# A change to a kernel

A Trainium2 kernel in raw Bass. Each change is traced through the code before it is run; then its result is given, and at the end why.

## The inputs

From the reference program:

~~~python
D_MODEL = 2048
BATCH = 1
SEQ = 512
DEPTH = 1
D_MIX = D_MODEL
W_POOL = D_MIX // 4
W_CONV = D_MIX // 4
W_DSA = D_MIX // 4
W_NSA = D_MIX - W_POOL - W_CONV - W_DSA
HEAD_DIM = 128
POOL_WINDOWS = (2, 4, 8, 16)
N_POOL_GROUPS = len(POOL_WINDOWS)
POOL_GROUP = W_POOL // N_POOL_GROUPS
CONV_WIDTH = 31
DSA_HEADS = W_DSA // HEAD_DIM
IDX_HEADS = 8
IDX_DIM = 64
DSA_TOPK_MAX = 256
NSA_HEADS = W_NSA // HEAD_DIM
NSA_CMP_BLOCK = 32
NSA_CMP_STRIDE = 16
NSA_SEL_BLOCK = 64
NSA_SEL_TOPK = 16
NSA_WINDOW = 512
Q_BLOCK = 128
D_FF = ((8 * D_MODEL + 3 * 256 - 1) // (3 * 256)) * 256
DN_ALPHA = (2 * DEPTH) ** 0.25
DN_BETA = (8 * DEPTH) ** -0.25
ATTN_SCALE = HEAD_DIM ** -0.5
IDX_SCALE = (IDX_HEADS * IDX_DIM) ** -0.5
IN_SIZES = (
    W_POOL,
    W_CONV, W_CONV,
    W_DSA, HEAD_DIM, HEAD_DIM,
    IDX_HEADS * IDX_DIM, IDX_DIM, IDX_HEADS,
    W_NSA,
    HEAD_DIM, HEAD_DIM,
    HEAD_DIM, HEAD_DIM,
    HEAD_DIM, HEAD_DIM,
    NSA_HEADS * 3,
)
def setup_inputs(seed: int = 0) -> dict:
    key = jax.random.key(seed)
    ks = jax.random.split(key, 24)
    L = DEPTH
    def nrm(k, shape, scale):
        return jax.random.normal(k, shape, jnp.float32) * scale
    return {
        'x': nrm(ks[0], (BATCH, SEQ, D_MODEL), 1.0),
        'w_in': nrm(ks[1], (L, D_MODEL, D_IN), D_MODEL ** -0.5),
        'w_out': nrm(ks[2], (L, D_MIX, D_MODEL), D_MIX ** -0.5 * DN_BETA),
        'pool_w': nrm(ks[3], (L, N_POOL_GROUPS, POOL_GROUP, POOL_GROUP), POOL_GROUP ** -0.5),
        'pool_scale': 1.0 + nrm(ks[4], (L, W_POOL), 0.1),
        'conv_w': nrm(ks[5], (L, CONV_WIDTH, W_CONV), CONV_WIDTH ** -0.5),
        'conv_b': nrm(ks[6], (L, W_CONV), 0.02),
        'conv_ln_g': 1.0 + nrm(ks[7], (L, W_CONV), 0.05),
        'conv_ln_b': nrm(ks[8], (L, W_CONV), 0.02),
        'conv_pw_w': nrm(ks[9], (L, W_CONV, W_CONV), W_CONV ** -0.5),
        'conv_pw_b': nrm(ks[10], (L, W_CONV), 0.02),
        'cmp_pos_k': nrm(ks[11], (L, NSA_CMP_BLOCK, HEAD_DIM), 0.1),
        'cmp_pos_v': nrm(ks[12], (L, NSA_CMP_BLOCK, HEAD_DIM), 0.1),
        'cmp_k_w1': nrm(ks[13], (L, NSA_CMP_BLOCK * HEAD_DIM, HEAD_DIM), (NSA_CMP_BLOCK * HEAD_DIM) ** -0.5),
        'cmp_k_w2': nrm(ks[14], (L, HEAD_DIM, HEAD_DIM), HEAD_DIM ** -0.5),
        'cmp_v_w1': nrm(ks[15], (L, NSA_CMP_BLOCK * HEAD_DIM, HEAD_DIM), (NSA_CMP_BLOCK * HEAD_DIM) ** -0.5),
        'cmp_v_w2': nrm(ks[16], (L, HEAD_DIM, HEAD_DIM), HEAD_DIM ** -0.5),
        'ln1_g': 1.0 + nrm(ks[17], (L, D_MODEL), 0.05),
        'ln1_b': nrm(ks[18], (L, D_MODEL), 0.02),
        'ln2_g': 1.0 + nrm(ks[19], (L, D_MODEL), 0.05),
        'ln2_b': nrm(ks[20], (L, D_MODEL), 0.02),
        'w_gate_up': nrm(ks[21], (L, D_MODEL, 2 * D_FF), D_MODEL ** -0.5),
        'w_down': nrm(ks[22], (L, D_FF, D_MODEL), D_FF ** -0.5 * DN_BETA),
    }
def setup_inputs(seed=0):
    import zlib
    import numpy as np
    out = dict(_drawn_inputs(seed))
    spreads = {}
    factors = {'conv_b': 8.0,
     'conv_ln_g': 6.256,
     'conv_ln_b': 24.303,
     'conv_pw_b': 8.0,
     'cmp_pos_k': 8.0,
     'cmp_pos_v': 7.445,
     'cmp_k_w1': 4.116,
     'cmp_k_w2': 4.119,
     'ln1_b': 2.731,
     'ln2_b': 2.875,
     'pool_scale': 3.813}
    for name, (base, spread) in spreads.items():
        noise = np.random.default_rng([zlib.crc32(name.encode()), seed]).standard_normal(out[name].shape)
        drawn = base * np.exp(spread * noise) if base else spread * noise
        out[name] = jnp.asarray(drawn.astype(out[name].dtype))
    for name, factor in factors.items():
        out[name] = (out[name] * factor).astype(out[name].dtype)
    return out
~~~

## The kernel

This version passes the check below. Parts that the changes do not touch are left out, as marked.

~~~python
from collections import namedtuple
from contextlib import ExitStack
import numpy as np
import concourse.bass as bass
from concourse import mybir
F32 = mybir.dt.float32
F32R = mybir.dt.float32r
ALU = mybir.AluOpType
ACT = mybir.ActivationFunctionType
AX = mybir.AxisListType
P = 128
SEQ = 512
D_MODEL = 2048
KT = D_MODEL // P
TT = SEQ // P
# ... lines 16 to 20 left out
CMP_BLOCK, CMP_STRIDE = 32, 16
# ... lines 22 to 30 left out
SLAB = 2048
# ... lines 32 to 37 left out
N_IN = 33
N_OUT = 16
# ... lines 40 to 62 left out
X1_BANKS = [0, 1, 2, 3, 4, 5, 0, 1, 2, 3, 6, 7, 0, 1, 2, 3]
SEL_OFF = [None, 0, 2 * P, 5 * P]
MIX_ORDER = [0, 1, 4, 5, 6, 7, 2, 3] + list(range(8, 16))
MIX_BANKS = [4, 5, 6, 7, 4, 5, 6, 7]
GRAN = SLAB // 2
SHIFT = 8
HALF_TOKS = SEQ // 2
# ... lines 70 to 76 stand in the diff
    return Chunk(g * 4 + (c + 4 * ahead), g * PER_GROUP + (CHUNK_AT[c] + PER_GROUP * ahead), CHUNK_AT[c],
                 g * 32 + (16 * (1 + c // 2) + 32 * ahead), g * 128 + (16 * (1, 2, 3, 8)[c] + 128 * ahead), c % 2,
                 (c + 2) % 4, g * (4 * P) + (c + 2 + 4 * ahead) * P)
def head_of(u):
# ... lines 81 to 83 left out
def build(nc, x, x_t, w_in, w_out, pool_w, pool_scale, conv_w, conv_b, conv_ln_g, conv_ln_b, conv_pw_w,
          conv_pw_b, cmp_pos_k, cmp_pos_v, cmp_k_w1, cmp_k_w2, cmp_v_w1, cmp_v_w2, ln1_g, ln1_b,
          ln2_g, ln2_b, w_gate_up, w_down, out):
    with ExitStack() as ctx:
        def sb(name, shape, dt=F32, where=ctx):
            return where.enter_context(nc.sbuf_tensor(name, shape, dt))
        def sem(name):
            return ctx.enter_context(nc.semaphore(name))
        psum = ctx.enter_context(nc.psum_tensor("psum", [P, 8, SEQ], F32))
        eps = sb("eps", [P, 1])
        std = sb("std", [P, TT])
        w_room = sb("w_room", [P, 4 * SLAB + P + SHIFT], F32R)
        w_hi, w_lo = (w_room[:, SHIFT + at:SHIFT + at + 2 * SLAB].rearrange("p (s n) -> p s n", s=2)
                      for at in (0, 2 * SLAB + P))
        act = sb("act", [P, 2, KT, SEQ], F32R)
        act_hi, act_lo = act[:, 0, :, :], act[:, 1, :, :]
        raw = sb("raw", [P, 2, SLAB])
# ... lines 101 to 104 left out
        ident = sb("ident", [P, P])
# ... lines 106 to 129 left out
            cmp_m = sbm("cmp_m", [P, 16])
            cmp_r = sbm("cmp_r", [P, 16])
        feed = ExitStack()
        feed_ctx = ctx.enter_context(feed)
        acc = sb("acc", [P, TT, D_MODEL], F32, feed)
# ... lines 135 to 148 stand in the diff
        first_norm = ExitStack()
# ... lines 150 to 158 stand in the diff
        x_raw = proj[:, 0:KT, :]
        vec_nat = sel[0:VEC_ROWS, 0:SEQ]
        pos_nat = sel[0:2 * CMP_BLOCK, SEQ:SEQ + P]
        later = cmp_p[:, 0:P]
# ... lines 163 to 165 left out
        squares = relu_ring
        rstd_conv = proj[:, S_CONV + 3, :]
        tmp_a, tmp_b = blk[:, 0, 0:SEQ], blk[:, 0, SEQ:2 * SEQ]
        cmp_pre = proj[0:N_CMP, S_IKWG, 0:2 * P]
        cmp_pT = blk[0:N_CMP, :, :].rearrange("c a b -> c (a b)").rearrange("c (h s) -> c h s", h=HEADS)
        spare_1, spare_2 = ((x_room[:, at:at + SLAB], x_room[:, at + SLAB:at + 2 * SLAB])
                            for at in (SHIFT, SHIFT + 2 * SLAB))
        late = [(x_room[:, at:at + GRAN], x_room[:, at + GRAN:at + 2 * GRAN]) for at in range(0, 8 * GRAN, 2 * GRAN)]
        raw_slot = [raw[:, i // 2, (i % 2) * GRAN:(i % 2 + 1) * GRAN] for i in range(4)] + \
            [raw_c[:, i, :] for i in range(2)]
        def ring_hi(at):
            r = at % 4
            return w_room[:, r * GRAN:r * GRAN + GRAN]
        def ring_lo(at):
            r = at % 4
            return w_room[:, P + (4 + r) * GRAN:P + (4 + r) * GRAN + GRAN]
        def h_part(j, part):
            return (h01, h23)[j // 2][:, part, j % 2, :]
        kh = KT // 2
        s_hi = {"s1": xs_1[:, :, 0, :], "s2": xs_2[:, :, 0, :], "s4": xs_4[:, :, 0, :],
# ... lines 186 to 192 stand in the diff
        hid = temps[:, 3:5, :].rearrange("p a n -> p (a n)")
        r1 = [psum[:, 4 + i, 0:HALF_TOKS] for i in range(2)]
        r2, r3 = psum[:, 6, 0:HALF_TOKS], psum[:, 7, 0:HALF_TOKS]
        pt_flat = pt[:, :, :].rearrange("p a b -> p (a b)")
        aux_weights = {"v0": proj[:, S_IQ:S_IQ + 4, :].rearrange("p k s -> p (k s)"), "v1": raw[:, 1, :],
                       "pool": pt_flat[:, 0:SEQ], "pw": pt_flat[:, SEQ:SEQ + SLAB]}
# ... lines 199 to 204 left out
        slab_done = sem("slab_done")
# ... lines 206 to 267 left out
        tile_added = sem("tile_added")
        var_ready = sem("var_ready")
        std_done = sem("std_done")
        rstd_ready = sem("rstd_ready")
# ... lines 272 to 277 stand in the diff
        hid_ready = sem("hid_ready")
# ... lines 279 to 285 stand in the diff
        hi_ready = sem("hi_ready")
        lo_ready = sem("lo_ready")
        t_ready = sem("t_ready")
        gran_done = sem("gran_done")
# ... lines 290 to 315 left out
        N_AUX = 2
        FF0 = N_IN + N_OUT
# ... lines 318 to 320 left out
        def tile_ready(eng, group, slab, i):
            if i < TT - 1:
                eng.wait_ge(tile_done, group * (TT - 1) + (i + 1))
            else:
                eng.wait_ge(slab_done, slab + 1)
        block = ctx.enter_context(nc.Block())
        @block.sync
        def _(sp):
            def load(slot, src, shape_k):
                dst = raw[:, slot, 0:shape_k * (SLAB // shape_k)].rearrange("p (k n) -> p k n", k=shape_k)
                nc.sync.dma_start(dst, src).then_inc(raw_loaded[slot], 16)
# ... lines 332 to 334 left out
            def w_part(j):
                n, k0, k1 = W_PARTS[j]
                dst = raw[:, n, k0 * P:k1 * P].rearrange("p (k n) -> p k n", n=P)
                nc.sync.dma_start(dst, win[:, k0:k1, C_IQ + n * P:C_IQ + (n + 1) * P]).then_inc(part_loaded[j], 16)
# ... lines 339 to 345 left out
            for src, at, n in rows:
                nc.sync.dma_start(sel[at:at + n, 0:SEQ], src).then_inc(small_loaded, 16)
# ... lines 348 to 373 left out
            def aux_load(name, src, k):
                dst = aux_weights[name].rearrange("p (k n) -> p k n", k=k)
                nc.sync.dma_start(dst, src).then_inc(aux_loaded[name], 16)
# ... lines 377 to 393 left out
            nc.sync.dma_start(acc[:, :, :], x_dram).then_inc(resid_loaded, 16)
            nc.sync.dma_start(ln1_gain[:, :], ln1_g.to_broadcast([P, D_MODEL])).then_inc(ln_loaded, 16)
            nc.sync.dma_start(ln1_bias[:, :], ln1_b.to_broadcast([P, D_MODEL])).then_inc(ln_loaded, 16)
# ... lines 397 to 406 left out
            def block_load(slot, k_half, column):
                dst = raw_slot[slot].rearrange("p (k n) -> p k n", n=P)
                nc.sync.dma_start(dst, wgu[:, k_half * kh:(k_half + 1) * kh, column]).then_inc(block_loaded[slot], 16)
# ... lines 410 to 417 left out
            def load_down(slot, group, d):
                dst = raw_slot[slot].rearrange("p (k n) -> p k n", n=SEQ)
                n, half = d // 2, d % 2
# ... lines 421 to 428 left out
            sp.wait_ge(split_done, FF0 + 3)
            load_b11(2 * P, 0)
            load_b11(3 * P, 1)
            sp.wait_ge(split_done, FF0 + 4)
            load_b12(2 * P, 0)
            load_b12(3 * P, 1)
            with sp.Fori(0, FF_GROUPS - 1) as g:
                c2, c3, c4, c5 = (chunk_of(g, c) for c in range(4))
# ... lines 437 to 499 left out
            nc.sync.dma_start(ln2_gain[:, :], ln2_g.to_broadcast([P, D_MODEL])).then_inc(ln_loaded, 16)
            nc.sync.dma_start(ln2_bias[:, :], ln2_b.to_broadcast([P, D_MODEL])).then_inc(ln_loaded, 16)
            def store(i, ready, blocks):
                sp.wait_ge(y_ready[i], ready)
                cols = slice(blocks[0] * SEQ, (blocks[-1] + 1) * SEQ)
                nc.sync.dma_start(out_dram[:, i, cols], acc[:, i, cols]).then_inc(stored, 16)
# ... lines 506 to 511 left out
        def _(pool):
            nc.gpsimd.memset(ident[:, :], 0.0).then_inc(const_ready, 1)
# ... lines 514 to 516 left out
            def split(slot, loads, n, words=SLAB, dst=None, used=-1):
                hi, lo = dst or (w_hi[:, slot, 0:words], w_lo[:, slot, 0:words])
                pool.wait_ge(raw_loaded[slot], loads)
                if used == -1 and not (isinstance(n, int) and n < 2):
                    used = n - 1
                if not (isinstance(used, int) and used <= 0):
                    pool.wait_ge(slab_done, used)
                nc.gpsimd.sem_inc(split_begun, 1)
                nc.gpsimd.tensor_scalar(hi, raw[:, slot, 0:words], 1.0, 1.0, ALU.mult, ALU.mult)\
                    .then_inc(hi_done, 1)
                pool.wait_ge(hi_done, n + 1)
                nc.gpsimd.tensor_tensor(lo, raw[:, slot, 0:words], hi.bitcast(F32), ALU.subtract)\
                    .then_inc(split_done, 1)
# ... lines 530 to 557 left out
            odd = 16 * (N_IN // 2 + N_AUX // 2 - 1)
# ... lines 559 to 570 left out
            def split_piece(m, c):
                slot, cols = (m + 1) % 2, slice(c * SLAB // 4, (c + 1) * SLAB // 4)
                n_piece = 4 * m + c + 1
                if c == 0:
                    pool.wait_ge(raw_loaded[slot], (even, odd)[slot] + 16)
                    pool.wait_ge(slab_done, N_IN)
# ... lines 577 to 579 left out
                nc.gpsimd.tensor_tensor(w_lo[:, slot, cols], raw[:, slot, cols],
                                        w_hi[:, slot, cols].bitcast(F32), ALU.subtract).then_inc(piece_lo, 1)
# ... lines 582 to 591 left out
            def split_pairs(first, end):
                with pool.Fori(first, end) as c:
                    split(1, c * 16 + (odd + 16), 2 * c + N_IN)
                    split(0, c * 16 + (even + 16), 2 * c + (N_IN + 1))
            ff_pair = N_OUT // 2
            split_pairs(1, ff_pair - 2)
            split(1, odd + 16 * (ff_pair - 1), FF0 - 4)
            split(0, even + 16 * (ff_pair - 1), FF0 - 3, dst=spare_2, used=0)
            split(1, odd + 16 * ff_pair, FF0 - 2, dst=spare_1, used=0)
# ... lines 601 to 607 stand in the diff
            nc.gpsimd.tensor_tensor(acc[:, 0, :], acc[:, 0, :], ln2_gain[:, :], ALU.mult).then_inc(gained, 1)
            pool.wait_ge(gained, 1)
            nc.gpsimd.tensor_tensor(acc[:, 0, :], acc[:, 0, :], ln2_bias[:, :], ALU.add).then_inc(y_ready[0], 1)
        @block.tensor
        def _(pe):
            def passes(out_ap, stat_hi, stat_lo, mov_hi, mov_lo, first, last):
                nc.tensor.matmul(out_ap, stat_hi, mov_hi, start=first, stop=False)
                nc.tensor.matmul(out_ap, stat_hi, mov_lo, start=False, stop=False)
                return nc.tensor.matmul(out_ap, stat_lo, mov_hi, start=False, stop=last)
            pe.wait_ge(ident_ready, 1)
            for _ in range(24):
                nc.tensor.transpose(psum[:, 7, 0:P], ident[:, :], ident[:, :])
            def feature_slab(bank, slot, ready, m=P):
                pe.wait_ge(split_done, ready)
                for k in range(KT):
                    cols = slice(k * m, (k + 1) * m)
                    mm = passes(psum[0:m, bank, :], w_hi[:, slot, cols], w_lo[:, slot, cols],
                                act_hi[:, k, :], act_lo[:, k, :], k == 0, k == KT - 1)
                return mm
            def proj_slab(n, m=P, free=None):
# ... lines 628 to 630 left out
                feature_slab(parity, parity, n + 1, m).then_inc(slab_done, 1)
            def proj_pairs(first, count):
                with pe.Fori(0, count) as c:
                    for b in (1, 0):
                        pe.wait_ge(bank_free[b], c + ((first - 1) // 2 + (1 - b)))
                        feature_slab(b, b, 2 * c + (first + 2 - b)).then_inc(slab_done, 1)
            half_toks = SEQ // 2
            def part_slab(n, ks, done):
# ... lines 639 to 645 left out
                if ks[-1] == KT - 1:
                    mm.then_inc(slab_done, 1)
# ... lines 648 to 659 left out
            nc.tensor.transpose(psum[:, 7, 4 * VEC_ROWS:4 * VEC_ROWS + 2 * CMP_BLOCK], pos_nat,
                                ident[0:2 * CMP_BLOCK, 0:2 * CMP_BLOCK]).then_inc(vec_t, 1)
# ... lines 662 to 668 left out
            def logits(i):
                for h in range(IDX_HEADS):
# ... lines 671 to 673 left out
                    half = slice(64 * (h % 2), 64 * (h % 2) + 64)
# ... lines 675 to 716 left out
            def mix_product(m):
# ... lines 718 to 725 left out
                for c in range(4):
                    at = c * SEQ + (chunk - 4) * P
# ... lines 728 to 812 left out
            for g in range(TURN_LAG, N_TILES + WEIGH_LAG):
                i = g - (N_TILES + WEIGH_LAG - TT)
                if i >= 0:
# ... lines 816 to 821 left out
                    if i == TT - 1:
                        mm.then_inc(slab_done, 1)
# ... lines 824 to 840 left out
            for n in range(3):
                for part in range(1 if n == 0 else 0, 4):
# ... lines 843 to 846 left out
                    for i in range(TT):
# ... lines 848 to 850 left out
                        if i == TT - 1:
                            mm.then_inc(slab_done, 1)
                        elif part == 3:
                            mm.then_inc(tile_done, 1)
            pe.wait_ge(split_done, FF0 - 3)
# ... lines 856 to 858 left out
            mm.then_inc(slab_done, 1)
            def turn_x1(i):
                pe.wait_ge(x1_ready[i], 1)
                for q in range(4):
# ... lines 863 to 865 left out
                    elif e >= 6:
                        pe.wait_ge(x1_lo, e - 5)
                    elif e >= 4:
                        pe.wait_ge(tile_added, TILES0 + 12 + (e - 4) + 1)
                    for k in range(4):
                        mm = nc.tensor.transpose(psum[:, X1_BANKS[e], k * P:(k + 1) * P],
                                                 acc[:, i, (4 * q + k) * P:(4 * q + k + 1) * P], ident[:, :])
                    mm.then_inc(x1_t, 1)
            for i in range(TT):
                if i >= 2:
                    turn_x1(i - 2)
                parts = [(1, spare_2), (2, spare_1), (3, ring(FF0 - 3))]
                if i == TT - 1:
                    parts = parts[2:] + parts[:2]
                for e, (part, slab) in enumerate(parts):
                    if i == 0:
                        pe.wait_ge(split_done, FF0 - 3 + part)
                    mm = out_tile(3, part, i, slab, last=e == 2)
                    if i == TT - 1:
# ... lines 885 to 902 stand in the diff
                for v in range(2):
                    u = v if half == 0 else 1 - v
                    pe.wait_ge(split_done, FF0 + 1 + u)
                    for k in range(KT):
                        cols = slice(k * P, (k + 1) * P)
                        mm = passes(psum[:, 4 + u, toks], w_hi[:, 1 - u, cols], w_lo[:, 1 - u, cols],
# ... lines 909 to 926 stand in the diff
            early, after = slice(0, HALF_TOKS), slice(HALF_TOKS, SEQ)
            def product(ch, e, out_ap, mov_hi, mov_lo, opens):
                pe.wait_ge(lo_ready, ch.q + e + 1)
                stat_hi, stat_lo = ring_hi(ch.at + e), ring_lo(ch.at + e)
                for k in range(kh):
                    cols = slice(k * P, (k + 1) * P)
# ... lines 933 to 937 left out
                                          skip_group_check=not opens)
                mm.then_inc(gran_done, 1)
            def chunk(ch, first=False):
                pe.wait_ge(c11_done, ch.m + 1)
# ... lines 942 to 960 stand in the diff
                pe.wait_ge(p67_copied, ch.m + 1)
                product(ch, 6, r2, act_hi[:, kh:KT, after], act_lo[:, kh:KT, after], False)
            def down_products(i, k, stat, w_h, w_l, col):
                toks, cols, out_ap = slice(i * P, (i + 1) * P), slice(col * SEQ, (col + 1) * SEQ), psum[:, stat, :]
                nc.tensor.matmul(out_ap, h_part(k, 0)[:, toks], w_h[:, cols], start=k == 0, stop=False)
                nc.tensor.matmul(out_ap, h_part(k, 1)[:, toks], w_h[:, cols], start=False, stop=False)
                return nc.tensor.matmul(out_ap, h_part(k, 0)[:, toks], w_l[:, cols], start=False, stop=k == 3)
            def down(g, pieces, ahead=0):
                for d in pieces:
                    n, half = d // 2, d % 2
# ... lines 971 to 973 left out
                    for i in range(TT):
                        if half == 0:
                            pe.wait_ge(tile_added, g * 16 + (4 * n + TILES0 + 12 + i + 1 + 16 * ahead))
                        for k in (2 * half, 2 * half + 1):
# ... lines 978 to 980 left out
                        elif half == 1:
# ... lines 982 to 1023 left out
        def _(act):
            def part_high(n, k0, k1):
                at = slice(k0 * P, k1 * P)
                nc.scalar.copy(w_hi[:, n % 2, at], raw[:, n % 2, at]).then_inc(part_hi, 1)
            for kind, j in FIRST_LOADS:
# ... lines 1029 to 1031 left out
                else:
                    act.wait_ge(x_loaded[j], 16)
                    for k in range(*X_PARTS[j]):
                        nc.scalar.copy(act_hi[:, k, :], x_raw[:, k, :]).then_inc(xt_hi, 1)
            act.wait_ge(raw_loaded[0], 16)
            act.wait_ge(slab_done, 1)
            part_high(2, 0, kh)
            part_high(2, kh, KT)
            def copy_out(n, slot, scale=1.0, rows=P):
                act.wait_ge(slab_done, n + 1)
                nc.scalar.activation(proj[0:rows, slot, :], psum[0:rows, n % 2, :], ACT.Copy,
                                     scale=scale).then_inc(bank_free[n % 2], 1)
            def conv_gate(c):
                n = N_CONV + 2 * c
                act.wait_ge(slab_done, n + 1)
# ... lines 1047 to 1089 left out
            for v, slot in enumerate((S_DV, S_SV, S_WV)):
                act.wait_ge(v_t, v + 1)
                nc.scalar.copy(proj[:, slot, :], psum[:, 4 + v, :]).then_inc(v_nat, 1)
            for kv in range(2):
                act.wait_ge(aux_used, 2 * kv + 2)
                nc.scalar.copy(cmp_pre[:, kv * P:(kv + 1) * P], psum[0:N_CMP, kv, 0:P]).then_inc(cmp_pre_ready, 1)
# ... lines 1096 to 1134 left out
            def turned(g):
# ... lines 1136 to 1139 left out
                dst = pt[:, u % 2, :].rearrange("p (b s) -> p b s", s=P)[:, i:i + 3 * i + 1:3, :]
                nc.scalar.copy(dst, psum[:, 4 + g % 2, 0:(i + 1) * P].rearrange("p (b s) -> p b s", s=P))\
                    .then_inc(pt_ready, 1)
            def head_out(u):
                if closes_head(u):
                    o = head_of(u)
                    act.wait_ge(pv_done, u + 1)
                    nc.scalar.copy(act_hi[:, MIX_ORDER[8 + o], :], psum[:, 6 + o % 2, :]).then_inc(mix_hi, 1)
# ... lines 1148 to 1154 left out
            def deviation(i, half):
                act.wait_ge(var_ready, TT * half + i + 1)
                nc.scalar.activation(std[:, i:i + 1], moments[:, i, 1:2], ACT.Sqrt, bias=eps[:, :])\
                    .then_inc(std_done, 1)
            def x1_high(i):
                for q in range(4):
                    e = 4 * i + q
# ... lines 1162 to 1167 stand in the diff
                x1_high(i - 1)
            x1_high(TT - 1)
            def gate(j):
                act.wait_ge(slab_done, FF0 + 2 + j)
                if j == 1:
# ... lines 1173 to 1183 stand in the diff
                nc.scalar.copy(ring_hi(at), src).then_inc(hi_ready, 1)
            def chunk_high(ch, e):
                if e == 0:
                    act.wait_ge(block_loaded[2 + ch.par], ch.k1)
                elif e in (1, 2):
                    act.wait_ge(t_ready, ch.m * 4 + e)
                elif e == 3:
                    act.wait_ge(block_loaded[4], ch.k2)
                elif e == 4:
                    act.wait_ge(t_ready, ch.m * 4 + 3)
                elif e == 5:
                    act.wait_ge(block_loaded[5], ch.k2)
                else:
                    act.wait_ge(t_ready, ch.m * 4 + 4)
                high(ch.at + e, raw_slot[(2 + ch.par, 2 + ch.par, 2 + ch.par, 4, ch.par, 5, 2 + ch.par)[e]])
# ... lines 1199 to 1201 left out
            def tail_high(d):
# ... lines 1203 to 1206 left out
                else:
                    nc.scalar.copy(late[d - 4][0], raw_slot[slot]).then_inc(hi_ready, 1)
# ... lines 1209 to 1211 left out
            def early_high(h, ready):
                act.wait_ge(h1_ready, ready)
                nc.scalar.copy(h_part(h, 0)[:, 0:HALF_TOKS], p6_temp).then_inc(hid_hi, 1)
            def after_high(h, ready):
                act.wait_ge(h2_ready, ready)
                nc.scalar.copy(h_part(h, 0)[:, HALF_TOKS:SEQ], p67_temp).then_inc(hid_hi, 1)
            def chunk(ch, following, earlier=None, held=False):
                act.wait_ge(gran_done, ch.q + 1)
                nc.scalar.copy(p1_temp[ch.par], r1[ch.par]).then_inc(p1_copied, 1)
# ... lines 1221 to 1224 left out
                nc.scalar.copy(p5_temp, r3).then_inc(p5_copied, 1)
# ... lines 1226 to 1228 left out
                nc.scalar.copy(p6_temp, r2).then_inc(p6_copied, 1)
                chunk_high(ch, 6)
# ... lines 1231 to 1234 left out
                nc.scalar.copy(p67_temp, r2).then_inc(p67_copied, 1)
# ... lines 1236 to 1246 left out
            def down(g, held, following):
                for d in range(8):
                    act.wait_ge(gran_done, g * PER_GROUP + (DOWN_AT + d + 1))
                    if d < 4:
                        down_high(g, d + 4)
                    else:
# ... lines 1253 to 1275 stand in the diff
            act.wait_ge(h2_ready, 1)
            nc.scalar.copy(h_part(1, 0)[:, 0:HALF_TOKS], p6_temp).then_inc(hid_hi, 1)
            s_high_parts(3)
            with act.Fori(0, FF_GROUPS - 1) as g:
                c2, c3, c4, c5 = (chunk_of(g, c) for c in range(4))
                chunk(c2, lambda e: chunk_high(c3, e), earlier=1)
                chunk(c3, lambda e: chunk_high(c4, e), earlier=2)
                chunk(c4, lambda d: down_high(g, d), earlier=3, held=True)
                down(g, c4, lambda e: chunk_high(c5, e))
                chunk(c5, lambda e: chunk_high(chunk_of(g, 0, 1), e))
            last = FF_GROUPS - 1
            c42, c43 = chunk_of(last, 0), chunk_of(last, 1)
            chunk(c42, lambda e: chunk_high(c43, e), earlier=1)
            chunk(c43, tail_pair, earlier=2)
            after_high(3, FF_CHUNKS - 1)
            for i in range(TT):
                deviation(i, 1)
                if i == 0:
                    act.wait_ge(rstd_ready, TT + i + 1)
                    nc.scalar.activation(acc[:, i, :], acc[:, i, :], ACT.Identity, bias=shift[:, i:i + 1],
                                         scale=rstd[:, i:i + 1]).then_inc(normal_done, 1)
        @block.vector
        def _(ve):
# ... lines 1299 to 1303 left out
            def part_low(n, k0, k1, count):
                at = slice(k0 * P, k1 * P)
                ve.wait_ge(part_hi, count)
                nc.vector.tensor_tensor(w_lo[:, n % 2, at], raw[:, n % 2, at], w_hi[:, n % 2, at].bitcast(F32),
                                        ALU.subtract).then_inc(part_lo, 1)
            for kind, j in FIRST_LOADS:
                if kind == "w":
                    part_low(*W_PARTS[j], j + 1)
                else:
                    for k in range(*X_PARTS[j]):
                        ve.wait_ge(xt_hi, k + 1)
                        nc.vector.tensor_tensor(act_lo[:, k, :], x_raw[:, k, :], act_hi[:, k, :].bitcast(F32),
                                                ALU.subtract).then_inc(xt_lo, 1)
# ... lines 1317 to 1325 left out
            def conv_value(c):
                n = N_CONV + 2 * c + 1
                copied(ve, n - 1)
                ve.wait_ge(slab_done, n + 1)
# ... lines 1330 to 1339 left out
            for i in range(1, TT):
# ... lines 1341 to 1343 left out
                for h in range(IDX_HEADS):
# ... lines 1345 to 1347 left out
                    if h > 0:
                        ve.wait_ge(relu_used, e)
                        nc.vector.scalar_tensor_tensor(out=score, in0=relu_ring[:, e % 6, 0:w], scalar=weight,
                                                       in1=score, op0=ALU.mult, op1=ALU.add).then_inc(relu_used, 1)
# ... lines 1352 to 1363 left out
            for c in range(4):
# ... lines 1365 to 1378 left out
                nc.vector.scalar_tensor_tensor(out=proj[:, CONV_OUT[c], :], in0=h_in, scalar=vecs[:, c, tap:tap + 1],
                                               in1=y, op0=ALU.mult, op1=ALU.add).then_inc(conv_out, 1)
            for g in range(4):
# ... lines 1382 to 1386 left out
                for s in range(g + 1):
                    step, dst = 2 ** s, bufs[s % 2]
# ... lines 1389 to 1402 left out
            nc.vector.tensor_tensor(tmp_a, tmp_a, proj[:, CONV_OUT[3], :], ALU.add).then_inc(channel_sum, 1)
            ve.wait_ge(mean_done, 1)
            for c in range(4):
                y = proj[:, CONV_OUT[c], :]
                nc.vector.tensor_tensor(y, y, psum[:, 2, :], ALU.subtract).then_inc(centred, 1)
# ... lines 1408 to 1415 left out
            for kv, slot in enumerate((S_CK, S_CV)):
                copied(ve, SLAB_OF[slot])
                src = proj[:, slot, :].rearrange("p (c b) -> p b c", b=CMP_STRIDE)
                dst = blk[:, kv, :].rearrange("p (l c) -> p l c", c=CMP_BLOCK)
                for a in range(2):
                    rows = slice(CMP_STRIDE * a, CMP_STRIDE * (a + 1))
                    at = pos[:, kv * CMP_BLOCK + CMP_STRIDE * a:kv * CMP_BLOCK + CMP_STRIDE * (a + 1)]
                    nc.vector.tensor_tensor(dst[:, rows, 0:N_CMP], src[:, :, a:a + N_CMP],
                                            at.unsqueeze(2).to_broadcast([P, CMP_STRIDE, N_CMP]),
                                            ALU.add).then_inc(blk_ready, 1)
# ... lines 1426 to 1524 left out
            def add_out(n, i):
                cols = acc[:, i, n * SEQ:(n + 1) * SEQ]
                tile_ready(ve, n, N_IN + 4 * n + 3, i)
                nc.vector.scalar_tensor_tensor(out=cols, in0=cols, scalar=ALPHA, in1=psum[:, 4 * (n % 2) + i, :],
                                               op0=ALU.mult, op1=ALU.add).then_inc(tile_added, 1)
                ve.wait_ge(tile_added, TILES0 + 4 * n + i + 1)
                link(nc.vector.bn_stats(stats[:, i, n, :], cols))
            def add_down(g, n, i):
# ... lines 1533 to 1537 left out
                nc.vector.tensor_tensor(cols, cols, psum[:, i, :], ALU.add).then_inc(tile_added, 1)
            def add_tail(i, n, bank, tiles, count):
                cols = acc[:, i, n * SEQ:(n + 1) * SEQ]
                ve.wait_ge(tail_tile, tiles)
                nc.vector.tensor_tensor(cols, cols, psum[:, bank, :], ALU.add).then_inc(tile_added, 1)
# ... lines 1543 to 1547 left out
            def rstd_of(i, half):
                ve.wait_ge(std_done, TT * half + i + 1)
# ... lines 1550 to 1553 left out
            def centre(i, cols, count, half):
                ve.wait_ge(var_ready, count)
                y = acc[:, i, cols]
                link(nc.vector.scalar_tensor_tensor(out=y, in0=y, scalar=moments[:, i, 0:1],
                                                    in1=gains[half][:, cols], op0=ALU.subtract, op1=ALU.mult))
            def scale_and_shift(i, cols, count, done, half):
                ve.wait_ge(rstd_ready, count)
                y = acc[:, i, cols]
                nc.vector.scalar_tensor_tensor(out=y, in0=y, scalar=rstd[:, i:i + 1], in1=biases[half][:, cols],
                                               op0=ALU.mult, op1=ALU.add).then_inc(done[i], 1)
            def x1_split(i):
# ... lines 1565 to 1571 stand in the diff
            ve.wait_ge(resid_loaded, 16)
            for n in range(3):
                for i in range(TT):
                    add_out(n, i)
            ve.wait_ge(ln_loaded, 32)
            for i in range(TT):
                add_out(3, i)
                moments_of(i)
                centre(i, slice(0, D_MODEL), i + 1, 0)
                rstd_of(i, 0)
                scale_and_shift(i, slice(0, D_MODEL), i + 1, x1_ready, 0)
# ... lines 1583 to 1603 stand in the diff
            def chunk_low(ch, e):
                b11, b12, b22, b21 = raw_slot[2 + ch.par], raw_slot[ch.par], raw_slot[4], raw_slot[5]
                low(ch.q + e, ring_hi(ch.at + e), ring_lo(ch.at + e), (b11, b11, b11, b22, b12, b21, b11)[e])
                if e == 0:
                    ve.wait_ge(block_loaded[ch.par], ch.k1)
                    nc.vector.tensor_tensor(b11, b12, b11, ALU.subtract).then_inc(t_ready, 1)
                elif e == 1:
                    ve.wait_ge(block_loaded[4], ch.k2)
                    nc.vector.tensor_tensor(b11, b22, b11, ALU.subtract).then_inc(t_ready, 1)
                    nc.vector.tensor_tensor(b12, b22, b12, ALU.subtract).then_inc(t_ready, 1)
                elif e == 2:
                    ve.wait_ge(block_loaded[5], ch.k2)
                    nc.vector.tensor_tensor(b11, b21, b11, ALU.subtract).then_inc(t_ready, 1)
# ... lines 1617 to 1619 left out
            def tail_low(d):
                hi, lo = ring_hi(CHUNK_AT[1] + 7 + d), ring_lo(CHUNK_AT[1] + 7 + d)
                ve.wait_ge(hi_ready, first_tail + 2 * d + 1)
                nc.vector.tensor_tensor(lo, raw_slot[TAIL_SLOTS[d][0]], hi.bitcast(F32), ALU.subtract)\
                    .then_inc(lo_ready, 1)
            def late_piece(piece):
                ve.wait_ge(hi_ready, first_tail + 2 * piece + 2)
                nc.vector.tensor_tensor(late[piece][1], raw_slot[TAIL_SLOTS[4 + piece][0]],
                                        late[piece][0].bitcast(F32), ALU.subtract).then_inc(late_low, 1)
            def early_low(h, count):
                ve.wait_ge(hid_hi, count)
                nc.vector.tensor_tensor(h_part(h, 1)[:, 0:HALF_TOKS], p6_temp,
                                        h_part(h, 0)[:, 0:HALF_TOKS].bitcast(F32), ALU.subtract).then_inc(hid_lo, 1)
            def after_low(h, count):
                ve.wait_ge(hid_hi, count)
                nc.vector.tensor_tensor(h_part(h, 1)[:, HALF_TOKS:SEQ], p67_temp,
                                        h_part(h, 0)[:, HALF_TOKS:SEQ].bitcast(F32), ALU.subtract).then_inc(hid_lo, 1)
            def chunk(ch, following, earlier=None, held=False):
# ... lines 1638 to 1644 left out
                nc.vector.tensor_tensor(p6_temp, p6_temp, p1, ALU.add).then_inc(p16_ready, 1)
# ... lines 1646 to 1648 left out
                nc.vector.tensor_tensor(p6_temp, r3, p6_temp, ALU.add).then_inc(c12_done, 1)
                following(0)
                ve.wait_ge(p67_copied, ch.m + 1)
                nc.vector.tensor_tensor(p67_temp, p67_temp, p1, ALU.add).then_inc(p167_ready, 1)
                ve.wait_ge(p5_copied, ch.m + 1)
                ve.wait_ge(p167_ready, ch.m + 1)
                nc.vector.tensor_tensor(p67_temp, p67_temp, p5_temp, ALU.add).then_inc(c22_ready, 1)
# ... lines 1656 to 1661 left out
                nc.vector.tensor_tensor(p1, r2, p1, ALU.add).then_inc(c21_done, 1)
# ... lines 1663 to 1668 left out
            def down(g, held, following):
                ve.wait_ge(scaled, TT)
                for d in range(8):
                    if d % 2 == 1:
                        for i in range(TT):
                            add_down(g, d // 2, i)
                    if d < 4:
                        down_low(g, d + 4)
                    else:
# ... lines 1678 to 1698 stand in the diff
            chunk_low(c2, 1)
            ve.wait_ge(slab_done, FF0 + 4)
            ve.wait_ge(silu_done, 2)
            ve.wait_ge(hid_lo, 2)
            nc.vector.tensor_tensor(hid, psum[:, 7, :], silu_g, ALU.mult).then_inc(h2_ready, 1)
# ... lines 1704 to 1706 left out
            chunk_low(c2, 2)
            chunk_low(c2, 3)
            s_low_parts(3)
            early_low(1, 3)
            with ve.Fori(0, FF_GROUPS - 1) as g:
                c2, c3, c4, c5 = (chunk_of(g, c) for c in range(4))
                chunk(c2, lambda e: chunk_low(c3, e), earlier=1)
# ... lines 1714 to 1716 left out
                chunk(c5, lambda e: chunk_low(chunk_of(g, 0, 1), e))
            last = FF_GROUPS - 1
            c42, c43 = chunk_of(last, 0), chunk_of(last, 1)
# ... lines 1720 to 1763 left out
~~~

## The check

Each version is built for the chip and then run in the instruction-level simulator with its race detector on. The run must end, and the outputs must be finite and agree with the reference within bounds. A version can fail by a data race, a semaphore race, a deadlock, NaN or inf, wrong values, a read of memory that it has not written, or a refusal by the build. The simulator fills memory that was never written with NaN and refuses most reads of bytes that still belong to an earlier tile. The race detector takes semaphore waits and drains, with what follows from them, as order. Queue order serves between TensorE's matmuls and transposes, except in the row-tile case below; on another engine it does not order a compute instruction's write after an earlier compute instruction's read, whatever the distance. It also counts as data races, when nothing orders them, two engines on one PSUM bank and 32-partition quadrant, reads included; two matmuls from different row tiles of one tiling mode into one bank and quadrant; and two Pool instructions in which different Q7 cores both read or both write the same 16 partitions, the cores being counted from each operand's start partition. A wait on an engine's compute instruction covers its earlier compute instructions. Most reads of SBUF or PSUM bytes last written under another tensor's name are refused, padding included.

## Change 1, to the kernel above

~~~diff
--- before.py
+++ after.py
@@ -70,7 +70,7 @@
 CHUNK_AT = (0, 7, 14, 29)
 DOWN_AT = 21
 PER_GROUP = 36
-S_ORDER = ("s1", "s2", "s4", "s3")
+S_ORDER = ("s2", "s4", "s1", "s3")
 TAIL_SLOTS = ((0, 22), (2, 22), (4, 83), (5, 83), (1, 22), (3, 22), (0, 23), (2, 23))
 Chunk = namedtuple("Chunk", "m q at k1 k2 par h col")
 def chunk_of(g, c, ahead=0):
@@ -135,14 +135,15 @@
         raw_c = sb("raw_c", [P, 2, GRAN], F32, feed)
         temps = sb("temps", [P, 5, HALF_TOKS], F32, feed)
         h01 = sb("h01", [P, 2, 2, SEQ], F32R, feed)
-        s_scope = ExitStack()
-        with s_scope:
-            s_nat = sb("s_nat", [P, 2, GRAN], F32, s_scope)
+        s1_scope = ExitStack()
+        with s1_scope:
+            s1 = sb("s1", [P, KT // 2, HALF_TOKS], F32, s1_scope)
         h23 = sb("h23", [P, 2, 2, SEQ], F32R, feed)
-        s2_scope = ExitStack()
-        with s2_scope:
-            below_s2 = sb("below_s2", [P, 2 * SLAB + SHIFT], F32, s2_scope)
-            s2_nat = sb("s2_nat", [P, 2, GRAN], F32, s2_scope)
+        a2_scope = ExitStack()
+        with a2_scope:
+            below_a2 = sb("below_a2", [P, 2 * SLAB + SHIFT], F32, a2_scope)
+            a21 = sb("a21", [P, KT // 2, HALF_TOKS], F32, a2_scope)
+            a22 = sb("a22", [P, KT // 2, HALF_TOKS], F32, a2_scope)
         x_room = sb("x_room", [P, 4 * SLAB + SHIFT], F32R, feed)
         xs_1, xs_2 = (x_room[:, SHIFT + at:SHIFT + at + 2 * SLAB].rearrange("p (k a n) -> p k a n", a=2, n=HALF_TOKS)
                       for at in (0, 2 * SLAB))
@@ -150,9 +151,16 @@
         with first_norm:
             ln1_gain = sb("ln1_gain", [P, D_MODEL], F32, first_norm)
             ln1_bias = sb("ln1_bias", [P, D_MODEL], F32, first_norm)
+        s2_scope = ExitStack()
+        with s2_scope:
+            s2 = sb("s2", [P, KT // 2, HALF_TOKS], F32, s2_scope)
         s4_scope = ExitStack()
         with s4_scope:
             xs_4 = sb("xs_4", [P, KT // 2, 2, HALF_TOKS], F32R, s4_scope)
+        a1_scope = ExitStack()
+        with a1_scope:
+            a11 = sb("a11", [P, KT // 2, HALF_TOKS], F32, a1_scope)
+            a12 = sb("a12", [P, KT // 2, HALF_TOKS], F32, a1_scope)
         ln2_gain = sb("ln2_gain", [P, D_MODEL], F32, feed)
         ln2_bias = sb("ln2_bias", [P, D_MODEL], F32, feed)
         gains, biases = (ln1_gain, ln2_gain), (ln1_bias, ln2_bias)
@@ -186,7 +194,7 @@
                 "s3": act_hi[:, 0:kh, HALF_TOKS:SEQ]}
         s_lo_part = {"s1": xs_1[:, :, 1, :], "s2": xs_2[:, :, 1, :], "s4": xs_4[:, :, 1, :],
                      "s3": act_lo[:, 0:kh, HALF_TOKS:SEQ]}
-        s_source = {"s1": s_nat, "s2": s2_nat, "s4": s_nat, "s3": s_nat}
+        s_source = {"s1": s1, "s2": s2, "s4": a12, "s3": a11}
         p1_temp = [temps[:, i, :] for i in range(2)]
         p5_temp, p6_temp, p67_temp = (temps[:, i, :] for i in (2, 3, 4))
         silu_g = temps[:, 1:3, :].rearrange("p a n -> p (a n)")
@@ -272,6 +280,7 @@
         x1_ready = [sem(f"x1_ready{i}") for i in range(TT)]
         x1_t = sem("x1_t")
         x1_hi = sem("x1_hi")
+        x1_kept = sem("x1_kept")
         x1_lo = sem("x1_lo")
         scaled = sem("scaled")
         silu_done = sem("silu_done")
@@ -279,7 +288,6 @@
         hid_hi = sem("hid_hi")
         hid_lo = sem("hid_lo")
         s_natural = sem("s_natural")
-        s_t = sem("s_t")
         s_high = sem("s_high")
         s_low = sem("s_low")
         block_loaded = [sem(f"block_loaded{i}") for i in range(6)]
@@ -601,7 +609,8 @@
             split(0, even + 16 * ff_pair, FF0 - 1, used=FF0 - 4)
             split(1, odd + 16 * (ff_pair + 1), FF0, used=FF0 - 3)
             split(0, even + 16 * (ff_pair + 1), FF0 + 1, used=FF0 - 2)
-            split(1, odd + 16 * (ff_pair + 2), FF0 + 2, dst=(w_hi[:, 0, :], w_lo[:, 0, :]))
+            pool.wait_ge(x1_ready[TT - 1], 1)
+            split(1, odd + 16 * (ff_pair + 2), FF0 + 2, dst=spare_1, used=FF0)
             split(0, even + 16 * (ff_pair + 2), FF0 + 3, dst=(w_hi[:, 1, :], w_lo[:, 1, :]))
             pool.wait_ge(ln_loaded, 64)
             pool.wait_ge(normal_done, 1)
@@ -885,18 +894,6 @@
                         mm.then_inc(slab_done, 1)
                     elif e == 2:
                         mm.then_inc(tile_done, 1)
-            def turn_s(e):
-                source = s_source[S_ORDER[e]]
-                for t in range(2):
-                    pe.wait_ge(s_natural, 2 * e + t + 1)
-                    for q in range(2):
-                        b = 2 * t + q
-                        if e > 0:
-                            pe.wait_ge(s_low, 4 * (e - 1) + b + 1)
-                        for k in range(4):
-                            mm = nc.tensor.transpose(psum[:, b, k * P:(k + 1) * P],
-                                                     source[:, t, (4 * q + k) * P:(4 * q + k + 1) * P], ident[:, :])
-                        mm.then_inc(s_t, 1)
             for half in range(2):
                 pe.wait_ge(x1_lo, 8 * half + 8)
                 toks = slice(half * half_toks, (half + 1) * half_toks)
@@ -909,18 +906,16 @@
                                     act_hi[:, k, toks], act_lo[:, k, toks], k == 0, k == KT - 1)
                         if half == 0 and (v, k) in ((0, 1), (1, KT // 2 - 1)):
                             turn_x1(2 + v)
-                        if half == 1 and v == 1 and k == KT // 2 - 1:
-                            turn_s(0)
                     if half == 1:
                         mm.then_inc(slab_done, 1)
+            pe.wait_ge(x1_kept, 4 * TT)
             for u in range(2):
                 pe.wait_ge(split_done, FF0 + 3 + u)
+                slab_hi, slab_lo = spare_1 if u == 0 else (w_hi[:, 1, :], w_lo[:, 1, :])
                 for k in range(KT):
                     cols = slice(k * P, (k + 1) * P)
-                    mm = passes(psum[:, 6 + u, :], w_hi[:, u, cols], w_lo[:, u, cols],
+                    mm = passes(psum[:, 6 + u, :], slab_hi[:, cols], slab_lo[:, cols],
                                 act_hi[:, k, :], act_lo[:, k, :], k == 0, k == KT - 1)
-                    if (u, k) in ((0, 1), (0, 12), (1, 3)):
-                        turn_s({(0, 1): 1, (0, 12): 2, (1, 3): 3}[u, k])
                 mm.then_inc(slab_done, 1)
             pe.wait_ge(hid_ready, 1)
             nc.tensor.sem_inc(c11_done, 2)
@@ -942,19 +937,19 @@
                 product(ch, 0, r1[ch.par], act_hi[:, 0:kh, early], act_lo[:, 0:kh, early], True)
                 pe.wait_ge(c12_done, ch.m + 1)
                 if first:
-                    pe.wait_ge(s_low, 4)
+                    pe.wait_ge(s_low, 6)
                 product(ch, 1, r3, s_hi["s1"], s_lo_part["s1"], True)
                 pe.wait_ge(c21_done, ch.m + 1)
                 if first:
-                    pe.wait_ge(s_low, 8)
+                    pe.wait_ge(s_low, 6)
                 product(ch, 2, r2, s_hi["s2"], s_lo_part["s2"], True)
                 pe.wait_ge(p5_copied, ch.m + 1)
                 if first:
-                    pe.wait_ge(s_low, 12)
+                    pe.wait_ge(s_low, 6)
                 product(ch, 3, r3, s_hi["s4"], s_lo_part["s4"], False)
                 pe.wait_ge(p6_copied, ch.m + 1)
                 if first:
-                    pe.wait_ge(s_low, 16)
+                    pe.wait_ge(s_low, 8)
                 product(ch, 4, r2, s_hi["s3"], s_lo_part["s3"], False)
                 pe.wait_ge(p1_copied, ch.m + 1)
                 product(ch, 5, r1[ch.par], act_hi[:, kh:KT, early], act_lo[:, kh:KT, early], False)
@@ -1162,6 +1157,13 @@
                     act.wait_ge(x1_t, e + 1)
                     nc.scalar.copy(act_hi[:, 4 * q:4 * q + 4, i * P:(i + 1) * P],
                                    psum[:, X1_BANKS[e], :].rearrange("p (k s) -> p k s", k=4)).then_inc(x1_hi, 1)
+                for q in range(4):
+                    kept = ((a11, a12), (a21, a22))[i // 2][q // 2]
+                    if i == TT - 1:
+                        act.wait_ge(x1_lo, 4 * i + q + 1)
+                    nc.scalar.copy(kept[:, 4 * (q % 2):4 * (q % 2) + 4, (i % 2) * P:(i % 2 + 1) * P],
+                                   psum[:, X1_BANKS[4 * i + q], :].rearrange("p (k s) -> p k s", k=4))\
+                        .then_inc(x1_kept, 1)
             deviation(0, 0)
             for i in range(1, TT):
                 deviation(i, 0)
@@ -1173,11 +1175,17 @@
                     act.wait_ge(hid_ready, 1)
                 nc.scalar.activation(silu_g, psum[:, 4 + 2 * j, :], ACT.Silu).then_inc(silu_done, 1)
             def s_high_parts(e):
-                for b in range(4):
-                    t, q = b // 2, b % 2
-                    act.wait_ge(s_t, 4 * e + b + 1)
-                    nc.scalar.copy(s_hi[S_ORDER[e]][:, 4 * q:4 * q + 4, t * P:(t + 1) * P],
-                                   psum[:, b, :].rearrange("p (k s) -> p k s", k=4)).then_inc(s_high, 1)
+                name = S_ORDER[e]
+                if name == "s2":
+                    act.wait_ge(s_natural, 6)
+                elif name == "s4":
+                    act.wait_ge(s_natural, 8)
+                    act.wait_ge(s_low, 2)
+                elif name == "s1":
+                    act.wait_ge(slab_done, FF0 + 3)
+                for t in range(2):
+                    ks = slice(4 * t, 4 * t + 4)
+                    nc.scalar.copy(s_hi[name][:, ks, :], s_source[name][:, ks, :]).then_inc(s_high, 1)
             def residual(i):
                 nc.scalar.mul(acc[:, i, :], acc[:, i, :], ALPHA).then_inc(scaled, 1)
             def high(at, src):
@@ -1253,23 +1261,18 @@
                         following(d - 4)
                 early_high(held.h, held.m + 1)
                 after_high(held.h, held.m + 2)
+            s_high_parts(0)
             gate(0)
-            s_high_parts(0)
             act.wait_ge(hid_ready, 1)
             nc.scalar.copy(h_part(0, 0), hid).then_inc(hid_hi, 2)
-            act.wait_ge(s_t, 8)
-            act.wait_ge(s_natural, 6)
+            c2 = chunk_of(0, 0)
+            chunk_high(c2, 0)
             s_high_parts(1)
             s_high_parts(2)
             gate(1)
-            c2 = chunk_of(0, 0)
-            chunk_high(c2, 0)
-            act.wait_ge(s_natural, 8)
-            residual(0)
-            residual(1)
             chunk_high(c2, 1)
-            residual(2)
-            residual(3)
+            for i in range(TT):
+                residual(i)
             act.wait_ge(slab_done, FF0 + 4)
             chunk_high(c2, 2)
             chunk_high(c2, 3)
@@ -1565,7 +1568,10 @@
                 for q in range(4):
                     e = 4 * i + q
                     here = (slice(None), slice(4 * q, 4 * q + 4), slice(i * P, (i + 1) * P))
-                    ve.wait_ge(x1_hi, e + 1)
+                    if i < TT - 1:
+                        ve.wait_ge(x1_kept, e + 1)
+                    else:
+                        ve.wait_ge(x1_hi, e + 1)
                     nc.vector.tensor_tensor(act_lo[here],
                                             psum[:, X1_BANKS[e], :].rearrange("p (k s) -> p k s", k=4),
                                             act_hi[here].bitcast(F32), ALU.subtract).then_inc(x1_lo, 1)
@@ -1583,21 +1589,18 @@
                 if i > 0:
                     x1_split(i - 1)
             x1_split(TT - 1)
-            def combine(e, out_nat, in0, in1, op):
+            def combine(e, out, in0, in1, op):
                 for t in range(2):
-                    nc.vector.tensor_tensor(out_nat[:, t, :], in0(t), in1(t), op).then_inc(s_natural, 1)
-            def first_half(i):
-                return acc[:, i, 0:GRAN]
-            def second_half(i):
-                return acc[:, i, GRAN:D_MODEL]
+                    ks = slice(4 * t, 4 * t + 4)
+                    nc.vector.tensor_tensor(out[:, ks, :], in0[:, ks, :], in1[:, ks, :], op).then_inc(s_natural, 1)
+                ve.wait_ge(s_natural, 2 * e + 2)
             def s_low_parts(e):
                 name = S_ORDER[e]
-                for b in range(4):
-                    t, q = b // 2, b % 2
-                    here = (slice(None), slice(4 * q, 4 * q + 4), slice(t * P, (t + 1) * P))
-                    ve.wait_ge(s_high, 4 * e + b + 1)
-                    nc.vector.tensor_tensor(s_lo_part[name][here], psum[:, b, :].rearrange("p (k s) -> p k s", k=4),
-                                            s_hi[name][here].bitcast(F32), ALU.subtract).then_inc(s_low, 1)
+                for t in range(2):
+                    ks = slice(4 * t, 4 * t + 4)
+                    ve.wait_ge(s_high, 2 * e + t + 1)
+                    nc.vector.tensor_tensor(s_lo_part[name][:, ks, :], s_source[name][:, ks, :],
+                                            s_hi[name][:, ks, :].bitcast(F32), ALU.subtract).then_inc(s_low, 1)
             def low(q, hi, lo, src):
                 ve.wait_ge(hi_ready, q + 1)
                 nc.vector.tensor_tensor(lo, src, hi.bitcast(F32), ALU.subtract).then_inc(lo_ready, 1)
@@ -1678,21 +1681,19 @@
                         following(d - 4)
                 early_low(held.h, held.m * 2 + 5)
                 after_low(held.h, held.m * 2 + 6)
-            combine(0, s_nat, lambda t: first_half(2 + t), lambda t: second_half(2 + t), ALU.add)
-            ve.wait_ge(s_natural, 2)
-            combine(1, s2_nat, lambda t: s_nat[:, t, :], first_half, ALU.subtract)
+            ve.wait_ge(x1_kept, 4 * TT)
+            ve.wait_ge(x1_ready[TT - 1], 1)
+            combine(0, s1, a21, a22, ALU.add)
+            combine(1, s2, s1, a11, ALU.subtract)
+            combine(2, a11, a11, a21, ALU.subtract)
+            combine(3, a12, a12, s2, ALU.subtract)
             s_low_parts(0)
-            ve.wait_ge(s_t, 4)
-            ve.wait_ge(s_natural, 4)
-            combine(2, s_nat, second_half, lambda t: s2_nat[:, t, :], ALU.subtract)
             ve.wait_ge(slab_done, FF0 + 2)
             ve.wait_ge(silu_done, 1)
             nc.vector.tensor_tensor(hid, psum[:, 5, :], silu_g, ALU.mult).then_inc(hid_ready, 1)
-            s_low_parts(1)
             ve.wait_ge(hid_hi, 2)
             nc.vector.tensor_tensor(h_part(0, 1), hid, h_part(0, 0).bitcast(F32), ALU.subtract).then_inc(hid_lo, 2)
-            ve.wait_ge(s_t, 12)
-            combine(3, s_nat, first_half, lambda t: first_half(2 + t), ALU.subtract)
+            s_low_parts(1)
             s_low_parts(2)
             c2 = chunk_of(0, 0)
             chunk_low(c2, 0)
~~~

### Trace

1. The hunks, in order.
- `S_ORDER` becomes s2, s4, s1, s3.
- The SBUF scopes change. `s_nat` becomes `s1`. `s2_nat` becomes `a21` and `a22` above `below_a2`. New `s2` and new `a11`, `a12` scopes follow `first_norm`.
- `s_source` is remapped.
- Semaphore `x1_kept` is added and `s_t` is dropped.
- Pool puts slab FF0+2 into `spare_1` behind `x1_ready[3]`.
- PE loses `turn_s`, waits on `x1_kept` 16, and reads `spare_1` for u=0.
- PE `chunk` waits on `s_low` 6, 6, 6, 8.
- ACT `x1_high` gains four copies into `a11`, `a12`, `a21`, `a22`.
- ACT `s_high_parts` reads SBUF, and its calls are reordered.
- DVE `x1_split` waits on `x1_kept` for i<3.
- DVE `combine` and `s_low_parts` are rewritten, and their calls are reordered.

2. Where do the new tensors lie? Each `with` scope enters `nc.sbuf_tensor` and frees it on leaving, so the next allocation begins at the same base. The padding shows this. `below_a2` has 2*2048+8 words and then `a21` starts. `x_room` begins at the base of `below_a2`, and `spare_2` starts at 8+4096 words. So `a21` is the hi half of `spare_2` and `a22` its lo half. `s1` has 8*256 = 2048 words and shares its base with `h23`, which has 2048 words.

3. The same rule is applied above `x_room`. `ln1_gain` takes words 0..2047 and `ln1_bias` takes 2048..4095, then `first_norm` is left. `s2` takes 0..2047 and is left. `xs_4` takes 0..4095 and is left. `a11` takes 0..2047 and `a12` takes 2048..4095, and both are left. `ln2_gain` and `ln2_bias` take the same range. Nothing persistent is entered between these scopes. So `a11` shares bytes with `ln1_gain`, `s2` and half of `xs_4`, and `a12` shares bytes with `ln1_bias`. The peak does not grow, so no space question arises.

4. When is `a11` first written? ACT runs `deviation(0, 0)`, then for i=1 `deviation(1, 0)` and `x1_high(0)`. That does four hi copies on `x1_t` 1..4, and then the new loop. For i=0, q=0, `kept` is `((a11, a12), (a21, a22))[0][0]`, which is `a11[:, 0:4, 0:128]`. That touches words 0..127, 256..383, 512..639 and 768..895 of the `ln1_gain` row. q=1 touches the upper half of `a11`. q=2 and q=3 touch `a12`, which is `ln1_bias`. The only new wait is `if i == TT - 1`, so none applies at i=0.

5. Who still reads `ln1_gain` then? DVE runs `centre(i, slice(0, D_MODEL), i + 1, 0)` for i=0..3, reading `gains[0][:, cols]` over all 2048 columns. `scale_and_shift` does the same with `ln1_bias`. Is `centre(1)` ordered before ACT's `a11` write?
- ACT has waited on `var_ready` 2 in `deviation(1, 0)`. That increment comes from the moments, before `centre(1)`.
- ACT has waited on `x1_t` 1..4. PE issues `turn_x1(0)` at i=2 of its loop, after `x1_ready[0]` and its own tile-1 products. `x1_ready[0]` covers only `scale_and_shift(0)`.
- `centre(1)` itself signals through `link`, and no printed ACT or PE wait picks that up.

So DVE's read of `ln1_gain` in `centre(1)` and ACT's write of `a11` start from the same `var_ready` 2 with nothing between them. `scale_and_shift(1)` reading `ln1_bias` against the q=2 copy into `a12` is in the same state, since ACT never waits on `x1_ready[1]` before it. This is an unordered write after read across engines.

6. Timing of that pair. ACT first does the `Sqrt` and four 512-wide copies from PSUM, each around half a microsecond by the Trainium skill's ScalarE page. DVE goes to `centre(1)` at once, about 2.2 us for 2048 fp32 elements with two tensor inputs. The read therefore probably starts first and the write comes late in it or just after it. The race detector needs only the missing order.

7. What of `centre(2)`? At i=1 DVE runs `x1_split(0)`, which waits on `x1_kept` 1..4. The copies of tile 0 are thus ordered before `centre(2)`. That read of `ln1_gain` is not a race with tile 0's copies, but it meets bytes last written as `a11`, a refused read. If the run got past it, the gain would be tile 0's x1 values. So the order is fixed here and the contents are not. This is later than step 5.

8. Further on, `combine(1, s2, s1, a11, ALU.subtract)` writes `s2` over `a11`, and `combine(2, a11, a11, a21, ...)` then reads `a11`: another foreign-name read. `s_high_parts` for "s4" writes `xs_4[:, k, 0, :]` for k=0..3 over `a11`, the source of "s3", and for k=4..7 over `a12`, its own source. The upper region cannot carry all these lives. These are reached only after the layer norm.

9. Remaining places. Do the `a21`, `a22` copies for i=2 harm `spare_2`? `turn_x1(2)` is issued after all `out_tile(3, ...)` products, and `x1_t` 9..12 covers them. That closes. Pool's write of `spare_1` waits on `slab_done` FF0, counted after the last output slab's matmul, and this also closes.

10. So ACT's second read of a bank precedes PE's rewrite and never overlaps DVE's read. For i=3 the order is reversed through `act.wait_ge(x1_lo, 4 * i + q + 1)`. PE's `x1_kept` 16 closes tile 3 before banks 6 and 7 are filled.

11. Counts: `s_low` rises by 2 per part, so 6 covers s2, s4 and s1, and 8 covers s3. `s_natural` 6 covers the third `combine` and 8 the fourth. ACT waits for `slab_done` FF0+3 before writing `xs_1` over `spare_1`, after PE's u=0 read. No deadlock appears: x1_split(0) waits on copies that need only `x1_t`.

12. Weighing. The overlay of `a11`/`a12` on live `ln1_gain`/`ln1_bias` is decisive. It is met first as ACT's unordered writes beside DVE's `centre(1)` and `scale_and_shift(1)`. The refused foreign-name read at `centre(2)` is the close rival, certain but later. The forecast is a data race, with the stale-name read as the alternative.

Verdict before the run: it fails with a data race (chance of passing: 4 in 100).

### Result

The version failed with a data race.

~~~text
RaceCondition: Single-core race (core 0)
WRITE(a11) without proper synchronization with prior op READ(ln1_gain) which is DVE instruction #647, but this WRITE is only synchronized with DVE instructions through #646.
Prior Instruction I-8425 : DVE TensorScalarPtr wait:S[var_ready]>=2 out=[dt.float32@acc_set+2048:[[8192, 128], [1, 2048]]] in=[dt.float32@acc_set+2048:[[8192, 128], [1, 2048]], dt.float32@moments_set+2:[[8, 128], [1, 1]], dt.float32@ln1_gain_set:[[2048, 128], [1, 2048]]] op0=AluOpType.subtract reverse0=False op1=AluOpType.mult reverse1=False apply_transpose=False is_tensor_scalar_addr=False is_scalar_tensor_tensor=True is_tensor_tensor_scan=False negate_second_output=False  update:S[dve]++1
Current Instruction I-6628 : ACT TensorCopy out=[dt.float32@a11_set:[[2048, 128], [256, 4], [1, 128]]] in=[dt.float32@psum_set:[[4096, 128], [1, 512]]]  update:S[x1_kept]++1
~~~

## Trying a fix

Step 5 found it. DVE #647 is `centre(1)` reading `ln1_gain` behind `var_ready` 2; ACT I-6628 is the first `x1_kept` copy into `a11`, ordered only through #646. Steps 7 and 8 also require `a11`, `a12`, `s2` and `xs_4` to stop sharing live bytes.

~~~diff
--- before.py
+++ after.py
@@ -71,5 +71,5 @@
 DOWN_AT = 21
 PER_GROUP = 36
-S_ORDER = ("s2", "s4", "s1", "s3")
+S_ORDER = ("s4", "s2", "s1", "s3")
 TAIL_SLOTS = ((0, 22), (2, 22), (4, 83), (5, 83), (1, 22), (3, 22), (0, 23), (2, 23))
 Chunk = namedtuple("Chunk", "m q at k1 k2 par h col")
@@ -135,4 +135,7 @@
         raw_c = sb("raw_c", [P, 2, GRAN], F32, feed)
         temps = sb("temps", [P, 5, HALF_TOKS], F32, feed)
+        s2_scope = ExitStack()
+        with s2_scope:
+            s2 = sb("s2", [P, KT // 2, HALF_TOKS], F32, s2_scope)
         h01 = sb("h01", [P, 2, 2, SEQ], F32R, feed)
         s1_scope = ExitStack()
@@ -152,14 +155,7 @@
             ln1_gain = sb("ln1_gain", [P, D_MODEL], F32, first_norm)
             ln1_bias = sb("ln1_bias", [P, D_MODEL], F32, first_norm)
-        s2_scope = ExitStack()
-        with s2_scope:
-            s2 = sb("s2", [P, KT // 2, HALF_TOKS], F32, s2_scope)
         s4_scope = ExitStack()
         with s4_scope:
             xs_4 = sb("xs_4", [P, KT // 2, 2, HALF_TOKS], F32R, s4_scope)
-        a1_scope = ExitStack()
-        with a1_scope:
-            a11 = sb("a11", [P, KT // 2, HALF_TOKS], F32, a1_scope)
-            a12 = sb("a12", [P, KT // 2, HALF_TOKS], F32, a1_scope)
         ln2_gain = sb("ln2_gain", [P, D_MODEL], F32, feed)
         ln2_bias = sb("ln2_bias", [P, D_MODEL], F32, feed)
@@ -195,5 +191,5 @@
         s_lo_part = {"s1": xs_1[:, :, 1, :], "s2": xs_2[:, :, 1, :], "s4": xs_4[:, :, 1, :],
                      "s3": act_lo[:, 0:kh, HALF_TOKS:SEQ]}
-        s_source = {"s1": s1, "s2": s2, "s4": a12, "s3": a11}
+        s_source = {"s1": s1, "s2": s2, "s4": a22, "s3": s1}
         p1_temp = [temps[:, i, :] for i in range(2)]
         p5_temp, p6_temp, p67_temp = (temps[:, i, :] for i in (2, 3, 4))
@@ -909,5 +905,5 @@
                     if half == 1:
                         mm.then_inc(slab_done, 1)
-            pe.wait_ge(x1_kept, 4 * TT)
+            pe.wait_ge(x1_kept, 8)
             for u in range(2):
                 pe.wait_ge(split_done, FF0 + 3 + u)
@@ -1158,6 +1154,6 @@
                     nc.scalar.copy(act_hi[:, 4 * q:4 * q + 4, i * P:(i + 1) * P],
                                    psum[:, X1_BANKS[e], :].rearrange("p (k s) -> p k s", k=4)).then_inc(x1_hi, 1)
-                for q in range(4):
-                    kept = ((a11, a12), (a21, a22))[i // 2][q // 2]
+                for q in range(4 if i >= 2 else 0):
+                    kept = (a21, a22)[q // 2]
                     if i == TT - 1:
                         act.wait_ge(x1_lo, 4 * i + q + 1)
@@ -1177,11 +1173,12 @@
             def s_high_parts(e):
                 name = S_ORDER[e]
-                if name == "s2":
-                    act.wait_ge(s_natural, 6)
-                elif name == "s4":
-                    act.wait_ge(s_natural, 8)
+                if name == "s4":
+                    act.wait_ge(s_natural, 10)
+                elif name == "s2":
                     act.wait_ge(s_low, 2)
                 elif name == "s1":
                     act.wait_ge(slab_done, FF0 + 3)
+                else:
+                    act.wait_ge(s_natural, 16)
                 for t in range(2):
                     ks = slice(4 * t, 4 * t + 4)
@@ -1263,4 +1260,5 @@
                 after_high(held.h, held.m + 2)
             s_high_parts(0)
+            s_high_parts(1)
             gate(0)
             act.wait_ge(hid_ready, 1)
@@ -1268,5 +1266,4 @@
             c2 = chunk_of(0, 0)
             chunk_high(c2, 0)
-            s_high_parts(1)
             s_high_parts(2)
             gate(1)
@@ -1569,6 +1566,6 @@
                     e = 4 * i + q
                     here = (slice(None), slice(4 * q, 4 * q + 4), slice(i * P, (i + 1) * P))
-                    if i < TT - 1:
-                        ve.wait_ge(x1_kept, e + 1)
+                    if i == TT - 2:
+                        ve.wait_ge(x1_kept, e - 7)
                     else:
                         ve.wait_ge(x1_hi, e + 1)
@@ -1593,6 +1590,10 @@
                 for t in range(2):
                     ks = slice(4 * t, 4 * t + 4)
-                    nc.vector.tensor_tensor(out[:, ks, :], in0[:, ks, :], in1[:, ks, :], op).then_inc(s_natural, 1)
+                    nc.vector.tensor_tensor(out[:, ks, :], in0(ks), in1(ks), op).then_inc(s_natural, 1)
                 ve.wait_ge(s_natural, 2 * e + 2)
+            def plain(source):
+                return lambda ks: source[:, ks, :]
+            def quadrant(part, k0, toks):
+                return lambda ks: part[:, k0 + ks.start:k0 + ks.stop, toks].bitcast(F32)
             def s_low_parts(e):
                 name = S_ORDER[e]
@@ -1682,11 +1683,15 @@
                 early_low(held.h, held.m * 2 + 5)
                 after_low(held.h, held.m * 2 + 6)
-            ve.wait_ge(x1_kept, 4 * TT)
+            ve.wait_ge(x1_kept, 8)
+            ve.wait_ge(x1_lo, 4 * TT)
             ve.wait_ge(x1_ready[TT - 1], 1)
-            combine(0, s1, a21, a22, ALU.add)
-            combine(1, s2, s1, a11, ALU.subtract)
-            combine(2, a11, a11, a21, ALU.subtract)
-            combine(3, a12, a12, s2, ALU.subtract)
+            early, after = slice(0, HALF_TOKS), slice(HALF_TOKS, SEQ)
+            combine(0, s1, plain(a21), plain(a22), ALU.add)
+            combine(1, s2, plain(s1), quadrant(act_hi, 0, early), ALU.subtract)
+            combine(2, s2, plain(s2), quadrant(act_lo, 0, early), ALU.subtract)
+            combine(3, a22, quadrant(act_hi, kh, early), plain(s2), ALU.subtract)
+            combine(4, a22, plain(a22), quadrant(act_lo, kh, early), ALU.add)
             s_low_parts(0)
+            s_low_parts(1)
             ve.wait_ge(slab_done, FF0 + 2)
             ve.wait_ge(silu_done, 1)
@@ -1694,6 +1699,9 @@
             ve.wait_ge(hid_hi, 2)
             nc.vector.tensor_tensor(h_part(0, 1), hid, h_part(0, 0).bitcast(F32), ALU.subtract).then_inc(hid_lo, 2)
-            s_low_parts(1)
             s_low_parts(2)
+            ve.wait_ge(s_low, 6)
+            combine(5, s1, quadrant(act_hi, 0, early), quadrant(act_hi, 0, after), ALU.subtract)
+            combine(6, s1, plain(s1), quadrant(act_lo, 0, early), ALU.add)
+            combine(7, s1, plain(s1), quadrant(act_lo, 0, after), ALU.subtract)
             c2 = chunk_of(0, 0)
             chunk_low(c2, 0)
~~~

No kept copy touches the first norm's bytes: tiles 0 and 1 are taken from `act_hi` plus `act_lo`. `s2` borrows `h01` before `hid_ready`, `s4` leaves `a22` before `xs_2` is written, and `s3` reuses `s1` after `s_low` 6. No space is added. The risks are the counts 8, 10 and 16, a left-out user of the bytes under `h01`, and the small rounding of the rebuilt halves. Chance of passing: 77 in 100.

The patched version passed the check.

The run bears out the rearranged buffers and the counts 8, 10 and 16; it was not made on a chip. The patch cures the fault: no kept copy lands on a live norm vector. It gives up the kept copies of tiles 0 and 1, whose quadrants are rebuilt from `act_hi` and `act_lo`, and `combine` is called eight times instead of four. No hunk was tested alone.

## Why change 1 failed

The deciding rule, from the stated check, is that engines are ordered only by waits and drains. Before the change ACT wrote that room as `xs_4`, behind `act.wait_ge(s_natural, 6)`, whose increments DVE makes after the whole norm.

A chip would be harmed too. The Trainium skill's architecture overview calls unsynchronised concurrent access to the same memory a real hazard. Even if `centre(1)` finished first, `centre(2)` follows `x1_split(0)`, so tile 0's kept copies have by then overwritten half of the gain (not run).

The trace in hindsight. Step 5 decided it, with steps 2 to 4 supplying the overlay.

Step 7, "the gain would be tile 0's x1 values", is too wide: tile 0 fills words 0..127 of each 256, 1024 of 2048. The rest is gain until tile 1's kept copies reach it, and those are not ordered after `centre(2)` either.

Step 10, "closes tile 3 before banks 6 and 7 are filled", names the wrong tile: `X1_BANKS` gives tile 3 banks 0 to 3, and banks 6 and 7 hold e=10 and 11, tile 2. The wait for 16 covers those as well.

Step 5 takes it unseen that the left-out lines of `turn_x1` add no order; the message settles that doubt. The foreign-name reads of steps 7 and 8 were not reached. In the patched version `a11` and `a12` are gone and `s2` lies in the room of `h01`, so the overlays behind those reads are gone too.

To carry over. When a new buffer is placed in the room of a closed scope, list the last reads and writes of each earlier tensor on those bytes, over all trips and not just for the first tile, and check that waits order the new buffer's first write after them.
